# A change to a kernel

A Trainium2 kernel in raw Bass for eight cores. Each change is traced through the code before it is run; then its result is given, and at the end why.

## The inputs

From the reference program:

~~~python
D_MODEL = 1024
BATCH = 32
SEQ = 256
DEPTH = 4
DEC_BATCH = 2
DEC_SEQ = 2048
PAST_LEN = 256
GRID_W = 64
N_HEADS = 8
HEAD_DIM = 64
ATTN_WIDTH = N_HEADS * HEAD_DIM
CONV_WIDTH = D_MODEL // 2
CONV_K = 3
D_FF = 4 * D_MODEL
WIN_R = 8
WIN_C = 16
Q_BLOCK = 128
IN_COLS = 3 * ATTN_WIDTH + 3 * CONV_WIDTH + 2 * D_MODEL
SPLIT_POINTS = (ATTN_WIDTH, 2 * ATTN_WIDTH, 3 * ATTN_WIDTH,
                3 * ATTN_WIDTH + CONV_WIDTH, 3 * ATTN_WIDTH + 2 * CONV_WIDTH,
                3 * ATTN_WIDTH + 3 * CONV_WIDTH, 3 * ATTN_WIDTH + 3 * CONV_WIDTH + D_MODEL)
SCALE = HEAD_DIM ** -0.5
ALPHA = (2.0 * DEPTH) ** 0.25
BETA = (8.0 * DEPTH) ** -0.25
LN_EPS = 1e-5
def setup_inputs(seed: int = 0) -> dict:
    key = jax.random.key(seed)
    ks = jax.random.split(key, 32)
    n = jax.random.normal
    f32 = jnp.float32
    d = D_MODEL
    return {
        'x_prompt': n(ks[0], (BATCH, SEQ, d), f32),
        'x_sample': n(ks[1], (DEC_BATCH, DEC_SEQ, d), f32),
        'cache_k': n(ks[2], (DEC_BATCH, DEPTH, N_HEADS, PAST_LEN, HEAD_DIM), f32),
        'cache_v': n(ks[3], (DEC_BATCH, DEPTH, N_HEADS, PAST_LEN, HEAD_DIM), f32),
        'c': n(ks[4], (DEC_BATCH, d), f32),
        'c_ctx': n(ks[5], (d,), f32),
        'w_mod': n(ks[6], (DEPTH, d, 6 * d), f32) * (0.5 * d ** -0.5),
        'b_mod': n(ks[7], (DEPTH, 6 * d), f32) * 0.01,
        'w_in': n(ks[8], (DEPTH, d, IN_COLS), f32) * d ** -0.5,
        'rpb': n(ks[9], (DEPTH, N_HEADS, 2 * WIN_R - 1, 2 * WIN_C - 1), f32) * 0.5,
        'conv_w': n(ks[10], (DEPTH, CONV_K, CONV_WIDTH), f32) * CONV_K ** -0.5,
        'conv_b': n(ks[11], (DEPTH, CONV_WIDTH), f32) * 0.01,
        'w_attn_proj': n(ks[12], (DEPTH, ATTN_WIDTH, d), f32) * ATTN_WIDTH ** -0.5,
        'w_conv_proj': n(ks[13], (DEPTH, CONV_WIDTH, d), f32) * CONV_WIDTH ** -0.5,
        'w_o': n(ks[14], (DEPTH, d, d), f32) * (BETA * d ** -0.5),
        'ln1_g': 1.0 + 0.01 * n(ks[15], (DEPTH, d), f32),
        'ln1_b': 0.01 * n(ks[16], (DEPTH, d), f32),
        'w1': n(ks[17], (DEPTH, d, D_FF), f32) * d ** -0.5,
        'b1': 0.01 * n(ks[18], (DEPTH, D_FF), f32),
        'w2': n(ks[19], (DEPTH, D_FF, d), f32) * (BETA * D_FF ** -0.5),
        'b2': 0.01 * n(ks[20], (DEPTH, d), f32),
        'ln2_g': 1.0 + 0.01 * n(ks[21], (DEPTH, d), f32),
        'ln2_b': 0.01 * n(ks[22], (DEPTH, d), f32),
    }
~~~

## The kernel

This version passes the check below. Parts that the changes do not touch are left out, as marked.

~~~python
import numpy as np
from contextlib import ExitStack
import concourse.bass as bass
import concourse.mybir as mybir
from concourse.bass_utils import run_bass_kernel_spmd
F32 = mybir.dt.float32
BF16 = mybir.dt.bfloat16
AF = mybir.ActivationFunctionType
ALU = mybir.AluOpType
D = 1024
DEPTH = 4
H = 8
HD = 64
DFF = 4096
INC = 5120
SCALE = HD ** -0.5
ALPHA = (2.0 * DEPTH) ** 0.25
LN_EPS = 1e-5
EPS_P = LN_EPS / (ALPHA * ALPHA)
NEG = -30000.0
NCORES = 8
NKV = 2176
NFULL = 1984
NOUT = 1792
TS = (256, 768, 1280, 0, 1792)
TN = (512, 512, 512, 256, 192)
XOFF = (0, 4096, 8192, 12288, 14336)
ZW = 2032
EZ = 1806
TOP_ROWS = 18
JW = {0: (0, 2), 1: (0, 4), 2: (0, 6), 3: (0, 8), 4: (0, 8), 5: (2, 8), 6: (4, 8), 7: (6, 8)}
TO = {3: 0, 4: 8, 0: 16, 2: 18, 1: 24, 6: 28, 7: 32, 5: 34}
TO_EDGE = {4: 40, 5: 48}
NBLK = 56
QBLK = 14
UNITS = ("A0", "A1", "A2", "A3", "A4", "A5", "U0", "U1", "U2", "U3", "G0", "G1", "G2", "G3", "G4", "G5", "G6", "B0", "B1", "M0", "M1", "M2")
UNITS_OF = {"k": ("A0", "A1"), "v": ("A4", "A2"), "q": ("A3", "A5"), "u": ("A0", "A1"), "cg": ("A4", "A2"),
            "ga0": ("A0", "A1"), "bg": ("A4", "A2"), "ap0": ("A3",), "ga1": ("B0", "B1"), "ap1": ("A5",),
            "gc0": ("A0", "A1"), "cp0": ("A3",), "gc1": ("A4", "A2"), "cp1": ("A5",), "wo": ("U0", "U1", "U2", "U3")}
W1_UNITS = (("A0", "A1", "A4", "A2"), ("U2", "U3", "G0", "G1"))
MOD_UNITS = ("G6", "M0", "M1", "M2")
MOD_AT = 3
W2_UNITS = (("A3", "A5", "U0", "U1"), ("G2", "G3", "G4", "G5"))
NPB, NPT, NSC = 5, 6, 6
DVE_TILES = (2, 3)
SEMS = (("pe_out", "act_out", "dve_out", "pool_out", "const_in", "kv_x_in", "kctx_in", "vctx_in", "mask0", "mask1", "y_out")
        + tuple(f"x_in{t}" for t in range(5)) + tuple(f"spill{t}" for t in range(4))
        + tuple(f"stage{k}" for k in range(NSC)) + tuple("w_" + u for u in UNITS))
CO = {}
# ... lines 50 to 54 left out
NCONST = _at
class Counts:
    def __init__(self, sems, table):
        self.sems, self.table = sems, table
        self.reached, self.events = {}, {}
    def sig(self, sem, *names, by=1):
        self.reached[sem] = self.reached.get(sem, 0) + by
        for n in names:
            self.events[n] = (sem, self.reached[sem])
        return self.sems[sem], by
    def at(self, *name):
        if self.table is None:
            return self.sems["pe_out"], 1
        sem, value = self.table[name]
        return self.sems[sem], value
class Ring:
    def __init__(self, n):
        self.n, self.order, self.place = n, [], {}
    def take(self, *name):
        self.place[name] = len(self.order)
        self.order.append(name)
    def slot(self, *name):
        return self.place[name] % self.n
    def before(self, *name):
        k = self.place[name] - self.n
        return self.order[k] if k >= 0 else None
class Places:
    def __init__(self):
        self.last, self.had, self.where = {}, {}, {}
        self.turn = 0
    def take(self, places, *name):
        self.where[name] = tuple(places)
        self.had[name] = [self.last[p] for p in places if p in self.last]
        for p in places:
            self.last[p] = name
    def rotate(self, *name):
        self.take((self.turn % 7,), *name)
        self.turn += 1
def full_tiles(l):
    return (0, 1, 2, 3, 4) if l == 0 else (0, 1, 2, 3)
def kv_tiles(l):
    return ((0, 512), (1, 512), (2, 512), (3, 256)) + (((4, 384),) if l == 0 else ((4, 256),) if l == 1 else ())
def z_tiles(l):
    return ((0, 512), (1, 512), (2, 512), (3, 256)) + (((4, 224),) if l == 0 else ((4, 32),) if l == 1 else ())
# ... lines 99 to 132 left out
def beats(l):
# ... lines 134 to 148 left out
    for b in range(len(steps)):
        between.append(units[upto * len(units) // total:(upto + share[b]) * len(units) // total])
        upto += share[b]
    return steps, between
def mlp_items(l):
    return [(g, t) for g in range(4) for t in full_tiles(l)]
def mod_halves(l, k):
    j = k - MOD_AT
    return (j // 2, j % 2) if l + 1 < DEPTH and 0 <= j < 24 else None
def plan():
    bank, unit = Places(), Places()
    R = {"p": Ring(NPB), "pt": Ring(NPT), "sc": Ring(NSC)}
    for g in range(4):
# ... lines 162 to 164 left out
    def use(l, w):
        for kh, u in enumerate(UNITS_OF[w]):
            unit.take((u,), w, l, kh)
    def sums(l, which, t):
        bank.rotate("sum", l, which, t)
        bank.rotate("sq", l, which, t)
    def scratch(l, which, t):
        for n in ("mean", "rstd", "nmr"):
            R["sc"].take(n, l, which, t)
# ... lines 174 to 186 left out
    for l in range(DEPTH):
        tiles = full_tiles(l)
        last = tiles[-1]
# ... lines 190 to 244 left out
        for n, t in enumerate(tiles):
            for oc in range(8):
# ... lines 247 to 249 left out
                bank.rotate("wo", l, t, oc)
        def w1(g, t, norm=None):
            for fc in range(8):
                if norm is not None and fc == 4:
                    sums(l, 1, norm)
                    scratch(l, 1, norm)
                bank.rotate("w1", l, g, t, fc)
                R["pt"].take("w1", l, g, t, fc)
        items = mlp_items(l)
# ... lines 259 to 264 left out
            use(l + 1, "k")
            use(l + 1, "v")
            use(l + 1, "q")
        def mod_half(k):
            m = mod_halves(l, k)
            if m:
                unit.take((MOD_UNITS[(2 * m[0] + m[1]) % 4],), "mod", l + 1, *m)
                if m[1] == 0:
                    bank.take((7,), "mod", l + 1, m[0])
        w1(*items[0], last)
        for k, (g, t) in enumerate(items):
            if k + 1 < len(items):
                w1(*items[k + 1])
            mod_half(2 * k)
            for oc in range(8):
                if g == 3 and t != tiles[0] and oc == 4:
                    sums(l, 2, tiles[tiles.index(t) - 1])
                    scratch(l, 2, tiles[tiles.index(t) - 1])
                bank.rotate("w2", l, g, t, oc)
# ... lines 284 to 288 left out
def emit(table):
    nc = bass.Bass("TRN2", target_bir_lowering=False)
    def din(name, shape, dt=F32):
        return nc.dram_tensor(name, list(shape), dt, kind="ExternalInput").ap()
    def dout(name, shape):
        return nc.dram_tensor(name, list(shape), F32, kind="ExternalOutput").ap()
# ... lines 295 to 310 left out
    xs_d = [nc.dram_tensor(f"xs{t}", [128, 8 * TN[t]], F32).ap() for t in range(4)]
    es = ExitStack()
    def sb(name, shape, dt):
        return es.enter_context(nc.sbuf_tensor(name, list(shape), dt))
    X = sb("X", [128, 15872], F32)
    HM = sb("HM", [128, 8, NKV], BF16)
    GK = sb("GK", [128, 14336], BF16)
    ZB = sb("ZB", [128, 8192], BF16)
    QB = sb("QB", [128, 8192], BF16)
    RING = [sb(f"RG{i}", [128, 2048], BF16) for i in range(6)]
    SCR = sb("SCR", [128, NSC * 512], F32)
    PT = [sb(f"PT{i}", [128, 512], BF16) for i in range(NPT)]
    KCX = sb("KCX", [128, 4, 256], BF16)
    VCX = sb("VCX", [128, 1536], BF16)
    MODV = sb("MODV", [128, 2, 48, 2], F32)
    DER = sb("DER", [128, 7, 2, 8], F32)
    CST = sb("CST", [128, NCONST], F32)
    ONES = sb("ONES", [128, 128], BF16)
    SCB = sb("SCB", [128, 8, 2], BF16)
    EPSC = sb("EPSC", [128, 1], F32)
    PS = [es.enter_context(nc.psum_tensor(f"PS{i}", [128, 1024], F32)) for i in range(4)]
    sems = {n: es.enter_context(nc.semaphore("s_" + n)) for n in SEMS}
    XB = X[:, :].bitcast(BF16)
    SC = [SCR[:, 512 * i:512 * (i + 1)] for i in range(NSC)]
    MS = [X[:, 896 * i:896 * (i + 1)] for i in range(2)]
    EM = [XB[:, at_:at_ + 7168].rearrange("p (h f) -> p h f", h=2) for at_ in (3584, 24576)]
    V = XB[:, 10752:10752 + 13056].rearrange("p (c h f) -> p c h f", c=17, h=4)
    KT = GK[:, 0:8704].rearrange("p (h t) -> p h t", h=4)
    PB = [GK[:, 8704 + 1024 * i:8704 + 1024 * (i + 1)].rearrange("p (e n) -> p e n", e=2) for i in range(NPB)]
    GA = GK[:, :].rearrange("p (c t) -> p c t", c=8)
    GE = VCX[:, :].rearrange("p (c t) -> p c t", c=8)
    VCX4 = VCX[:, :].rearrange("p (c h f) -> p c h f", c=2, h=4)
    Z = ZB[:, 0:4 * ZW].rearrange("p (c w) -> p c w", c=4)
    HID = [ZB[:, 4096 * i:4096 * (i + 1)].rearrange("p (c n) -> p c n", c=8) for i in range(2)]
    QA = QB[:, 0:4 * NFULL].rearrange("p (h t) -> p h t", h=4)
    YS2 = QB[:, 0:4096].rearrange("p (c n) -> p c n", c=8)
    XK = QB[:, 0:3072].bitcast(F32).rearrange("p (c n) -> p c n", c=8)
    PLACE = {f"A{i}": RING[i][:, :] for i in range(6)}
# ... lines 349 to 352 left out
    C = Counts(sems, table)
    sig, at = C.sig, C.at
    bank, unit, R = plan()
    def ps(*name):
        b = bank.where[name][0]
        return PS[b // 2][:, (b % 2) * 512:(b % 2) * 512 + 512]
    def wunit(*name):
        return PLACE[unit.where[name][0]].rearrange("p (k n) -> p k n", k=4)
    def wsem(*name):
        return "w_" + unit.where[name][0]
# ... lines 363 to 370 left out
    WIN_COLS = {"q": 0, "k": 512, "v": 1024, "u": 1536, "bg": 2048, "cg": 2560, "ga0": 3072, "ga1": 3584, "gc0": 4096, "gc1": 4608}
    def vslot(chunk):
        return (chunk - 2) % 17
    def zview(cc, t, shift, n=None):
        if t == 4:
            return Z[:, cc, EZ + shift:EZ + shift + (n or 192)]
        if t == 3:
            return Z[:, cc, shift:shift + 256]
        b = 258 * (1 + 2 * t)
        return Z[:, cc, b:b + 516].rearrange("p (s w) -> p s w", w=258)[:, :, shift:shift + 256]
    def like_z(ap, t):
        return ap.rearrange("p (s w) -> p s w", w=256) if t < 3 else ap
    def tensor_program(e):
        def claim(*name):
            for freed in bank.had[name]:
                e.wait_ge(*at("psg_read", *freed))
        def group(name, n, halves, lhs, rhs, part=None, chunks=None):
            if not part:
                claim(*name)
            nk = 4 * len(halves)
            for kc in range(nk) if part is None else range(4 * part, 4 * part + 4):
                w = wunit(*halves[kc // 4])[:, kc % 4, :]
                if chunks:
                    e.wait_ge(*at(*chunks, kc))
                mm = e.matmul(ps(*name)[:, 0:n], lhsT=lhs(w, kc), rhs=rhs(w, kc), start=(kc == 0), stop=(kc == nk - 1))
            return mm
        def loaded(*halves):
            for w in halves:
                e.wait_ge(*at("w", *w))
        def mod_half_group(l, g, half):
            if half == 0:
                for kh in range(2):
                    e.wait_ge(*at("w", "mod", l, g, kh))
                claim("mod", l, g)
            for fl in (2 * half, 2 * half + 1):
                for kc in range(8):
                    mm = e.matmul(ps("mod", l, g)[:, 2 * fl:2 * fl + 2],
                                  lhsT=wunit("mod", l, g, kc // 4)[:, kc % 4, fl * 128:(fl + 1) * 128], rhs=SCB[:, kc, :],
                                  start=(kc == 0), stop=(kc == 7))
            if half:
                mm.then_inc(*sig("pe_out", ("w_read", "mod", l, g, 0), ("w_read", "mod", l, g, 1), ("psg", "mod", l, g)))
        def kv(l, t, n, last, norm):
            wk = [("k", l, 0), ("k", l, 1)]
            wv = [("v", l, 0), ("v", l, 1)]
# ... lines 415 to 418 left out
            for i in range(4):
                mm = group(("k", l, t, i), n, wk, lambda w, kc: w[:, i * 128:(i + 1) * 128], lambda w, kc: HM[:, kc, tok(t, n)],
                           chunks=("h", l, t) if t < 4 and i == 0 else None)
                mm.then_inc(*sig("pe_out", ("psg", "k", l, t, i), *([("w_read",) + w for w in wk] if last and i == 3 else [])))
            if norm is not None:
                ln_sums(l - 1, 2, norm)
            if t == 0:
                loaded(*wv)
            for i in range(n // 128):
                mm = group(("v", l, t, i), 512, wv, lambda w, kc: HM[:, kc, TS[t] + i * 128:TS[t] + (i + 1) * 128], lambda w, kc: w)
                mm.then_inc(*sig("pe_out", ("psg", "v", l, t, i),
                                 *([("w_read",) + w for w in wv] if last and i == n // 128 - 1 else [])))
        def q_group(l, hp, t, last):
            wq = [("q", l, 0), ("q", l, 1)]
            if hp == 0 and t == 0:
                loaded(*wq)
            mm = group(("q", l, hp, t), TN[t], wq, lambda w, kc: w[:, hp * 128:(hp + 1) * 128], lambda w, kc: HM[:, kc, tok(t)])
            mm.then_inc(*sig("pe_out", ("psg", "q", l, hp, t), *([("w_read",) + w for w in wq] if last else [])))
        def z_group(kind, l, cc, t, n, half, first, last):
            wz = [(kind, l, 0), (kind, l, 1)]
            if first:
                loaded(*wz)
            mm = group((kind, l, cc, t), n, wz, lambda w, kc: w[:, cc * 128:(cc + 1) * 128], lambda w, kc: HM[:, kc, tok(t, n)],
                       half)
            if half:
                mm.then_inc(*sig("pe_out", ("psg", kind, l, cc, t), *([("w_read",) + w for w in wz] if last else [])))
# ... lines 445 to 498 left out
        def gates(l):
            tiles = full_tiles(l)
            for rnd, (gn, pn) in enumerate((("ga", "ap"), ("gc", "cp"))):
                for half in range(2):
# ... lines 503 to 505 left out
                    for t in tiles:
                        n = TN[t]
                        end = t == tiles[-1]
                        for ol in range(4):
# ... lines 510 to 527 left out
                            mm = group((pn, l, t, oc), n, wp, lambda w, kc: w[:, ol * 128:(ol + 1) * 128],
                                       lambda w, kc: QA[:, kc, tok(t)] if rnd == 0 else zview(kc, t, 1))
                            mm.then_inc(*sig("pe_out", ("psg", pn, l, t, oc), *([("proj", l, rnd)] if end and oc == 7 else []),
                                             *([("w_read",) + w for w in wp] if end and ol == 3 else [])))
        def wo(l, t, last, norm):
            ww = [[("wo", l, ch * 2 + kh) for kh in range(2)] for ch in range(2)]
            if t == 0:
                loaded(*ww[0], *ww[1])
            e.wait_ge(*at("g1", l, t, 7))
            for oc in range(8):
                if norm is not None and oc == 4:
                    ln_sums(l, 1, norm)
                mm = group(("wo", l, t, oc), TN[t], ww[oc // 4], lambda w, kc: w[:, (oc % 4) * 128:(oc % 4) * 128 + 128],
                           lambda w, kc: g1v(t, kc))
                mm.then_inc(*sig("pe_out", ("psg", "wo", l, t, oc), *([("wo", l, t)] if oc == 7 else []),
                                 *([("w_read",) + w for w in ww[0] + ww[1]] if last and oc == 7 else [])))
        def ln_sums(l, which, t):
            n = TN[t]
            claim("sum", l, which, t)
            claim("sq", l, which, t)
            for c in range(8):
                e.wait_ge(*at("ys", l, which, t, c))
                ys = YS2[:, c, 0:n] if which == 2 else g1v(t, c)
                e.matmul(ps("sum", l, which, t)[:, 0:n], lhsT=ONES[:, :], rhs=HM[:, c, tok(t)], start=(c == 0), stop=(c == 7))
                mm = e.matmul(ps("sq", l, which, t)[:, 0:n], lhsT=ONES[:, :], rhs=ys, start=(c == 0), stop=(c == 7))
            mm.then_inc(*sig("pe_out", ("psg", "sum", l, which, t), ("psg", "sq", l, which, t)))
        def w1(l, g, t, last, norm=None):
            ww = [[("w1", l, g, ch * 2 + kh) for kh in range(2)] for ch in range(2)]
            if t == 0:
                loaded(*ww[0], *ww[1])
            for fc in range(8):
                if norm is not None and fc == 4:
                    ln_sums(l, 1, norm)
                mm = group(("w1", l, g, t, fc), TN[t], ww[fc // 4], lambda w, kc: w[:, (fc % 4) * 128:(fc % 4) * 128 + 128],
                           lambda w, kc: HM[:, kc, tok(t)], chunks=("h2", l, t) if g == 0 and fc == 0 else None)
                mm.then_inc(*sig("pe_out", ("psg", "w1", l, g, t, fc),
                                 *([("w_read",) + w for w in ww[0] + ww[1]] if last and fc == 7 else [])))
        def w2(l, g, t, k, last, norm):
            ww = [[("w2", l, g, ch * 2 + kh) for kh in range(2)] for ch in range(2)]
            if t == 0:
                loaded(*ww[0], *ww[1])
            e.wait_ge(*at("ff", l, g, t, 7))
            for oc in range(8):
                if norm is not None and oc == 4:
                    ln_sums(l, 2, norm)
                mm = group(("w2", l, g, t, oc), TN[t], ww[oc // 4], lambda w, kc: w[:, (oc % 4) * 128:(oc % 4) * 128 + 128],
                           lambda w, kc: HID[k % 2][:, kc, 0:TN[t]])
                mm.then_inc(*sig("pe_out", ("psg", "w2", l, g, t, oc), *([("ff_read", l, k)] if oc == 7 else []),
                                 *([("w_read",) + w for w in ww[0] + ww[1]] if last and oc == 7 else [])))
        def mod_half(l, k):
            m = mod_halves(l, k)
            if m:
                mod_half_group(l + 1, *m)
# ... lines 581 to 585 left out
        for l in range(DEPTH):
# ... lines 587 to 592 left out
                    q_group(l, hp, t, hp == 3 and t == tiles[-1])
            attention(l)
            gates(l)
            for n, t in enumerate(tiles):
                wo(l, t, n == len(tiles) - 1, tiles[n - 1] if n else None)
            items = mlp_items(l)
            w1(l, 0, tiles[0], False, tiles[-1])
            for k, (g, t) in enumerate(items):
                if k + 1 < len(items):
                    w1(l, *items[k + 1], items[k + 1][1] == tiles[-1])
                mod_half(l, 2 * k)
                w2(l, g, t, k, t == tiles[-1], tiles[tiles.index(t) - 1] if g == 3 and t != tiles[0] else None)
                mod_half(l, 2 * k + 1)
        ln_sums(DEPTH - 1, 2, full_tiles(DEPTH - 1)[-1])
    def scalar_program(e):
        def staged(name, n):
            freed = R["sc"].before(*name)
            if freed:
                if freed[0] in "kv":
                    e.wait_ge(*at("stg_out", *freed))
                else:
                    e.wait_ge(*at("sc_read", *freed))
            e.activation(out=sc(*name)[:, 0:n], in_=ps(*name)[:, 0:n], func=AF.Identity).then_inc(
                *sig("act_out", ("stg",) + name))
        def k_evict(l, t, i, n):
            name = ("k", l, t, i)
            e.wait_ge(*at("psg", *name))
            if t < 4:
                staged(name, n)
            e.activation(out=KT[:, i, tok(t, n)], in_=ps(*name)[:, 0:n], func=AF.Identity).then_inc(
                *sig("act_out", ("psg_read",) + name, ("k_in", l, "act")))
        def v_evict(l, t, i):
            name = ("v", l, t, i)
            e.wait_ge(*at("psg", *name))
            if t < 4:
                staged(name, 512)
            if (t, i) in ((0, 0), (1, 3)):
                x = 1 if t == 0 else 2
                e.wait_ge(*(at("spill", l - 1, x) if l else at("h", 0, x)))
            e.activation(out=V[:, vslot(TS[t] // 128 + i), :, :].rearrange("p h (s f) -> p h s f", s=3)[:, :, 0:3:2, :],
                         in_=ps(*name).rearrange("p (h s f) -> p h s f", h=4, s=2), func=AF.Identity).then_inc(
                *sig("act_out", ("psg_read",) + name, ("v_in", l, "act")))
        def load_em(l, hp, n):
            h, qt = n // 4, n % 4
            k = (l, hp * 2 + h, qt)
            e.wait_ge(*at("ms", *k))
            if n == 0 and hp <= 1:
                for x in ((0, 1), (3,))[hp]:
                    e.wait_ge(*(at("spill", l - 1, x) if l else at("h", 0, x)))
                if hp == 1 and l <= 1:
                    e.wait_ge(*at("h", l, 4))
            if n == 0 and hp >= 2:
                e.wait_ge(*at("em_read", l, hp - 2))
            e.activation(out=EM[hp % 2][:, h, qt * QBLK * 64:(qt + 1) * QBLK * 64], in_=MS[n % 2], func=AF.Exp).then_inc(
                *sig("act_out", ("ms_read",) + k, ("em", l, hp)))
# ... lines 648 to 710 left out
        def ybys(l, which, t, c):
            n = TN[t]
            e.wait_ge(*at("x_sum", l, which, t, c))
            if which == 1 and c == 0:
                e.wait_ge(*at("wo", l, t))
            if which == 2 and c == 0 and t != 0:
                ts = full_tiles(l)
                e.wait_ge(*at("psg", "sq", l, 2, ts[ts.index(t) - 1]))
            ys = YS2[:, c, 0:n] if which == 2 else g1v(t, c)
            e.activation(out=HM[:, c, tok(t)], in_=xt(t)[:, c, :], func=AF.Identity).then_inc(*sig("act_out"))
            e.activation(out=ys, in_=xt(t)[:, c, :], func=AF.Square).then_inc(*sig("act_out", ("ys", l, which, t, c)))
        def rstd(l, which, t):
            n = TN[t]
            buf = sc("rstd", l, which, t)
            e.wait_ge(*at("var", l, which, t))
            e.activation(out=buf[:, 0:n], in_=buf[:, 0:n], func=AF.Ln, bias=EPSC[:, 0:1], scale=1.0).then_inc(
                *sig("act_out", ("var_ln", l, which, t)))
            e.wait_ge(*at("var_ln", l, which, t))
            e.activation(out=buf[:, 0:n], in_=buf[:, 0:n], func=AF.Exp, scale=-0.5).then_inc(
                *sig("act_out", ("rstd", l, which, t)))
        def modulated(l, which, t, c):
            k, names = (3, ("h2", l, t)) if which == 1 else (0, ("h", l + 1, t))
            if which == 2 and l + 1 == DEPTH:
                return
            e.wait_ge(*at("x_norm", l, which, t, c))
            e.activation(out=HM[:, c, tok(t)], in_=xt(t)[:, c, :], func=AF.Identity, bias=der(k + 1, t, c),
                         scale=der(k, t, c)).then_inc(*sig("act_out", names + (c,), names))
        def square(l, k, fc):
            g, t = mlp_items(l)[k]
            if fc == 0 and k >= 2:
                e.wait_ge(*at("ff_read", l, k - 2))
            e.wait_ge(*at("relu", l, g, t, fc))
            e.activation(out=HID[k % 2][:, fc, 0:TN[t]], in_=pt("w1", l, g, t, fc)[:, 0:TN[t]], func=AF.Square).then_inc(
                *sig("act_out", ("ff", l, g, t, fc), ("pt_read", "w1", l, g, t, fc)))
        def mlp(l):
            tiles = full_tiles(l)
            nt = len(tiles)
            for n, t in enumerate(tiles):
                for c in range(8):
                    ybys(l, 1, t, c)
                    if n >= 2:
                        modulated(l, 1, tiles[n - 2], c)
                if n:
                    rstd(l, 1, tiles[n - 1])
            for c in range(8):
                square(l, 0, c)
                modulated(l, 1, tiles[nt - 2], c)
            rstd(l, 1, tiles[-1])
            for c in range(8):
                square(l, 1, c)
                modulated(l, 1, tiles[-1], c)
            items = mlp_items(l)
            for k, (g, t) in enumerate(items):
                n = tiles.index(t)
                end = k + 1 == len(items)
                if not end and k >= 1:
                    for c in range(8):
                        square(l, k + 1, c)
                        if g == 3 and n >= 2:
                            modulated(l, 2, tiles[n - 2], c)
                if g == 3:
                    for c in range(8):
                        ybys(l, 2, t, c)
                        if n >= 2 and end:
                            modulated(l, 2, tiles[n - 2], c)
                    if n:
                        rstd(l, 2, tiles[n - 1])
        def ln_tail(l):
            tiles = full_tiles(l)
            kvt = kv_tiles(l + 1) if l + 1 < DEPTH else ()
            for n in range(max(2, len(kvt))):
                if n == 1:
                    rstd(l, 2, tiles[-1])
                for c in range(10):
                    if c < 8 and n < len(kvt):
                        kv_evict(l + 1, n, c)
                    if c >= 2 and n < 2:
                        modulated(l, 2, tiles[len(tiles) - 2 + n], c - 2)
                if n < min(4, len(kvt)):
                    load_em(l + 1, 0, 2 * n)
                    load_em(l + 1, 0, 2 * n + 1)
        def kv_evict(l, n, c):
            kvt = kv_tiles(l)
            t, nk = kvt[n]
            if t in DVE_TILES:
                return
            if c < 4:
                k_evict(l, t, c, nk)
            elif c - 4 < nk // 128:
                v_evict(l, t, c - 4)
# ... lines 801 to 814 left out
    def vector_program(e):
        def mod_in(l, g):
            e.wait_ge(*at("psg", "mod", l, g))
            b0 = CO["bmod"] + l * 48 + g * 4
            e.tensor_tensor(out=MODV[:, l % 2, g * 4:g * 4 + 4, :], in0=ps("mod", l, g)[:, 0:8].rearrange("p (f k) -> p f k", k=2),
                            in1=CST[:, b0:b0 + 4].unsqueeze(2).to_broadcast([128, 4, 2]), op=ALU.add).then_inc(
                *sig("dve_out", ("modv", l, g), ("psg_read", "mod", l, g)))
        def modv(l, k):
            return MODV[:, l % 2, k * 8:(k + 1) * 8, :].rearrange("p c k -> p k c")
        def both(name, l):
            return CST[:, CO[name] + l * 8:CO[name] + (l + 1) * 8].unsqueeze(1).to_broadcast([128, 2, 8])
# ... lines 826 to 843 left out
        def derive_next(l):
            e.wait_ge(*at("modv", l, 3))
            e.tensor_scalar_add(out=DER[:, 0, :, :], in0=modv(l, 1), scalar1=1.0).then_inc(*sig("dve_out", ("sc1", l)))
            e.wait_ge(*at("sc1", l))
            if l == 0:
                e.tensor_scalar_add(out=DER[:, 1, :, :], in0=modv(l, 0), scalar1=0.0).then_inc(*sig("dve_out", ("der_h", l)))
            else:
                e.tensor_tensor(out=DER[:, 1, :, :], in0=DER[:, 0, :, :], in1=both("l2b", l - 1), op=ALU.mult).then_inc(
                    *sig("dve_out", ("b_sc1", l)))
                e.tensor_tensor(out=DER[:, 0, :, :], in0=DER[:, 0, :, :], in1=both("l2g", l - 1), op=ALU.mult).then_inc(
                    *sig("dve_out"))
                e.wait_ge(*at("b_sc1", l))
                e.tensor_tensor(out=DER[:, 1, :, :], in0=DER[:, 1, :, :], in1=modv(l, 0), op=ALU.add).then_inc(
                    *sig("dve_out", ("der_h", l)))
            e.wait_ge(*at("der_h", l))
# ... lines 859 to 923 left out
        def kv_evict(l):
            for t in DVE_TILES:
                n = TN[t]
                if l and t == 2:
                    e.wait_ge(*at("spill", l - 1, t))
                for w, i in [("k", i) for i in range(4)] + [("v", i) for i in range(n // 128)]:
                    name = (w, l, t, i)
                    cols = n if w == "k" else 512
                    freed = R["sc"].before(*name)
                    if freed:
                        e.wait_ge(*at(*(("stg_out",) if freed[0] in "kv" else ("sc_read",)), *freed))
                    e.wait_ge(*at("psg", *name))
                    e.tensor_copy(out=sc(*name)[:, 0:cols], in_=ps(*name)[:, 0:cols]).then_inc(*sig("dve_out", ("stg",) + name))
                    if w == "k":
                        e.tensor_copy(out=KT[:, i, tok(t)], in_=ps(*name)[:, 0:n]).then_inc(
                            *sig("dve_out", ("psg_read",) + name, ("k_in", l, "dve")))
                    else:
                        e.tensor_copy(out=V[:, vslot(TS[t] // 128 + i), :, :].rearrange("p h (s f) -> p h s f", s=3)[:, :, 0:3:2, :],
                                      in_=ps(*name).rearrange("p (h s f) -> p h s f", h=4, s=2)).then_inc(
                            *sig("dve_out", ("psg_read",) + name, ("v_in", l, "dve")))
# ... lines 944 to 958 left out
        def gates(l):
# ... lines 960 to 977 left out
            for half in range(2):
                for t in tiles:
                    n = TN[t]
                    for ol in range(4):
# ... lines 982 to 992 left out
                        e.tensor_tensor(out=g1v(t, oc), in0=g1v(t, oc), in1=tmp[:, 0:n], op=ALU.add).then_inc(
                            *sig("dve_out", ("g1", l, t, oc), ("pt_read", "gconv", l, t, oc)))
        def residual(l, which, name, t, oc, kind, after=None):
            if after:
                e.wait_ge(*at(*after))
            e.wait_ge(*at("psg", *name))
            e.scalar_tensor_tensor(out=xt(t)[:, oc, :], in0=ps(*name)[:, 0:TN[t]], scalar=der(kind, t, oc), in1=xt(t)[:, oc, :],
                                   op0=ALU.mult, op1=ALU.add).then_inc(
                *sig("dve_out", ("x_sum", l, which, t, oc), ("psg_read",) + name, ("x_acc",) + name))
        def ln_chain(l, which, t):
            n = TN[t]
            mean, var, sq = (sc(x, l, which, t)[:, 0:n] for x in ("mean", "rstd", "nmr"))
            for x in ("mean", "rstd", "nmr"):
                freed = R["sc"].before(x, l, which, t)
                if freed and freed[0] in "kv":
                    e.wait_ge(*at("stg_out", *freed))
            e.wait_ge(*at("psg", "sum", l, which, t))
            e.tensor_scalar_mul(out=mean, in0=ps("sum", l, which, t)[:, 0:n], scalar1=1.0 / D).then_inc(
                *sig("dve_out", ("mean", l, which, t), ("psg_read", "sum", l, which, t)))
            e.wait_ge(*at("mean", l, which, t))
            e.tensor_tensor(out=sq, in0=mean, in1=mean, op=ALU.mult).then_inc(*sig("dve_out", ("mean_sq", l, which, t)))
            e.wait_ge(*at("mean_sq", l, which, t))
            e.scalar_tensor_tensor(out=var, in0=ps("sq", l, which, t)[:, 0:n], scalar=1.0 / D, in1=sq, op0=ALU.mult,
                                   op1=ALU.subtract).then_inc(
                *sig("dve_out", ("var", l, which, t), ("psg_read", "sq", l, which, t)))
        def ln_shift(l, which, t):
            n = TN[t]
            mean, rs, nmr = (sc(x, l, which, t)[:, 0:n] for x in ("mean", "rstd", "nmr"))
            e.wait_ge(*at("rstd", l, which, t))
            e.scalar_tensor_tensor(out=nmr, in0=mean, scalar=-1.0, in1=rs, op0=ALU.mult, op1=ALU.mult).then_inc(
                *sig("dve_out", ("nmr", l, which, t), ("sc_read", "mean", l, which, t)))
        def ln_apply(l, which, t, c):
            n = TN[t]
            x = xt(t)[:, c, :]
            if c == 0:
                ln_shift(l, which, t)
            e.tensor_tensor(out=x, in0=x, in1=sc("rstd", l, which, t)[:, 0:n], op=ALU.mult).then_inc(
                *sig("dve_out", ("x_rstd", l, which, t, c), ("sc_read", "rstd", l, which, t)))
            e.wait_ge(*at("x_rstd", l, which, t, c))
            e.tensor_tensor(out=x, in0=x, in1=sc("nmr", l, which, t)[:, 0:n], op=ALU.add).then_inc(
                *sig("dve_out", ("x_norm", l, which, t, c), ("sc_read", "nmr", l, which, t)))
        def relu(l, g, t, fc):
            freed = R["pt"].before("w1", l, g, t, fc)
            if freed:
                e.wait_ge(*at("pt_read", *freed))
            e.wait_ge(*at("psg", "w1", l, g, t, fc))
            e.tensor_scalar(out=pt("w1", l, g, t, fc)[:, 0:TN[t]], in0=ps("w1", l, g, t, fc)[:, 0:TN[t]],
                            scalar1=cst("b1", l * 32 + g * 8 + fc), scalar2=0.0, op0=ALU.add, op1=ALU.max).then_inc(
                *sig("dve_out", ("relu", l, g, t, fc), ("psg_read", "w1", l, g, t, fc)))
        def mod_turn(l, k):
            m = mod_halves(l, k)
            if m and m[1]:
                mod_in(l + 1, m[0])
        def mlp(l):
            tiles = full_tiles(l)
            nt = len(tiles)
            items = mlp_items(l)
            for n, t in enumerate(tiles):
                e.wait_ge(*at("x_back", l, t))
                for c in range(8):
                    residual(l, 1, ("wo", l, t, c), t, c, 2)
                    if n >= 2:
                        ln_apply(l, 1, tiles[n - 2], c)
                    if n and c == 5:
                        ln_chain(l, 1, tiles[n - 1])
            for c in range(8):
                relu(l, *items[0], c)
                ln_apply(l, 1, tiles[nt - 2], c)
                if c == 5:
                    ln_chain(l, 1, tiles[-1])
            for c in range(8):
                relu(l, *items[1], c)
                ln_apply(l, 1, tiles[-1], c)
            for k, (g, t) in enumerate(items):
                n = tiles.index(t)
                if k + 1 < len(items) and k >= 1:
                    for c in range(8):
                        relu(l, *items[k + 1], c)
                        if g == 3 and n >= 2:
                            ln_apply(l, 2, tiles[n - 2], c)
                for oc in range(8):
                    after = ("x_next", l, 1, t, oc) if g == 0 else ("x_acc", "w2", l, g - 1, t, oc)
                    residual(l, 2, ("w2", l, g, t, oc), t, oc, 5, after)
                    if oc == 3:
                        mod_turn(l, 2 * k)
                    if g == 3 and n >= 2 and k + 1 == len(items):
                        ln_apply(l, 2, tiles[n - 2], oc)
                    if g == 3 and n and oc == 5:
                        ln_chain(l, 2, tiles[n - 1])
                if g == 3 and n == 0 and l + 1 < DEPTH:
                    derive_next(l + 1)
            for c in range(8):
                ln_apply(l, 2, tiles[nt - 2], c)
            ln_chain(l, 2, tiles[-1])
            for c in range(8):
                ln_apply(l, 2, tiles[-1], c)
        e.memset(ONES[:, :], 1.0).then_inc(*sig("dve_out"))
        e.memset(EPSC[:, :], EPS_P).then_inc(*sig("dve_out", ("ones",)))
# ... lines 1091 to 1110 left out
    def gpsimd_program(e):
        def load(wd, l, r0, c0, *name):
            for freed in unit.had[name]:
                e.wait_ge(*at("w_read", *freed))
            e.dma_start(out=wunit(*name), in_=wd[l, r0:r0 + 512, c0:c0 + 512].rearrange("(k p) n -> p k n", p=128)).then_inc(
                *sig(wsem(*name), ("w",) + name, by=16))
        def load_in(l, w):
            for kh in range(2):
                load(win_d, l, kh * 512, WIN_COLS[w], w, l, kh)
        def load_ctx(l):
            e.dma_start(out=KCX[:, :, :], in_=kctx_d[l]).then_inc(*sig("kctx_in", ("kctx", l), by=16))
            e.dma_start(out=VCX[:, :].rearrange("p (c n) -> p c n", c=2), in_=vctx_d[l]).then_inc(
                *sig("vctx_in", ("vctx", l), by=16))
        def affine(l, which, t):
            if which == 2 and t == 4:
                return
            for c in range(8):
                if which == 1:
                    g, b, after = cst("l1g", l * 8 + c), der(6, t, c), ("h2", l, t, c)
                else:
                    g, b = cst("l2g", l * 8 + c), cst("l2b", l * 8 + c)
                    after = ("h", l + 1, t, c) if l + 1 < DEPTH else ("x_norm", l, 2, t, c)
                e.wait_ge(*at(*after))
                e.tensor_scalar(out=xt(t)[:, c, :], in0=xt(t)[:, c, :], scalar1=g, scalar2=b, op0=ALU.mult, op1=ALU.add).then_inc(
                    *sig("pool_out", ("x_next", l, which, t, c)))
        def load_mod(l, g, kh):
            load(wmod_d, l, kh * 512, g * 512, "mod", l, g, kh)
        def mod_half(l, k):
            m = mod_halves(l, k)
            if m:
                load_mod(l + 1, *m)
# ... lines 1142 to 1150 left out
        for l in range(DEPTH):
# ... lines 1152 to 1173 left out
            def load_w1(g):
                for ch in range(2):
                    for kh in range(2):
                        load(w1_d, l, kh * 512, g * 1024 + ch * 512, "w1", l, g, ch * 2 + kh)
            def load_w2(g):
                for ch in range(2):
                    for kh in range(2):
                        load(w2_d, l, g * 1024 + kh * 512, ch * 512, "w2", l, g, ch * 2 + kh)
            load_w1(0)
            nt = len(tiles)
            for t in tiles[:nt - 2]:
                affine(l, 1, t)
            load_w2(0)
            affine(l, 1, tiles[nt - 2])
            e.wait_ge(*at("psg", "sq", l, 1, tiles[-1]))
            load_w1(1)
            load_w2(1)
            if l + 1 < DEPTH:
                load_ctx(l + 1)
            affine(l, 1, tiles[-1])
            for k in range(-3, 2 * len(items)):
                if k == 2 * nt - 3:
                    load_w1(2)
                if k == 2 * nt - 1:
                    load_w2(2)
                if k == 4 * nt - 3:
                    load_w1(3)
                if k == 4 * nt - 1:
                    load_w2(3)
                mod_half(l, k + 4)
            if l + 1 < DEPTH:
                for w in ("k", "v", "q"):
                    load_in(l + 1, w)
            for t in tiles:
                affine(l, 2, t)
    def sync_program(e):
        def kv_out(l, t):
            for w in "kv":
                for i in range(4 if w == "k" else TN[t] // 128):
                    k = R["sc"].slot(w, l, t, i)
                    e.wait_ge(*at("stg", w, l, t, i))
                    if w == "k":
                        e.dma_start(out=kT_o[l, i * 128:(i + 1) * 128, tok(t)], in_=SC[k][:, 0:TN[t]]).then_inc(
                            *sig(f"stage{k}", ("stg_out", w, l, t, i), by=16))
                    else:
                        e.dma_start(out=v_o[l, TS[t] + i * 128:TS[t] + (i + 1) * 128, :], in_=SC[k][:, :]).then_inc(
                            *sig(f"stage{k}", ("stg_out", w, l, t, i), by=16))
        def spill(l, t):
            e.wait_ge(*at("x_next", l, 2, t, 7))
            e.dma_start(out=xs_d[t][:, :], in_=X[:, XOFF[t]:XOFF[t] + 8 * TN[t]]).then_inc(
                *sig(f"spill{t}", ("spill", l, t), by=16))
        def tables(l, hp, first, count):
            for n in range(first, first + count):
                k = (l, hp * 2 + n // 4, n % 4)
                if hp == 0 and n == 0:
                    e.wait_ge(*(at("spill", l - 1, 0) if l else at("h", 0, 0)))
                if hp or n >= 2:
                    m = hp * 8 + n - 2
                    e.wait_ge(*at("ms_read", l, m // 4, m % 4))
                e.dma_start(out=MS[n % 2], in_=mtab_d[l, k[1], :, k[2] * QBLK * 64:(k[2] + 1) * QBLK * 64]).then_inc(
                    *sig(f"mask{n % 2}", ("ms",) + k, by=16))
        def back(l, t):
            src = x_d[t] if l == 0 or t == 4 else xs_d[t]
            if l:
                e.wait_ge(*at("spill", l - 1, t))
            e.dma_start(out=X[:, XOFF[t]:XOFF[t] + 8 * TN[t]], in_=src[:, :]).then_inc(
                *sig(f"x_in{t}", ("x_back", l, t), by=16))
# ... lines 1241 to 1272 left out
        for k in range(NSC):
            last = [n for n in R["sc"].order if R["sc"].slot(*n) == k and n[0] in "kv"][-1]
            e.wait_ge(*at("stg_out", *last))
    with nc.Block() as block:
        @block.tensor
        def _(e):
            tensor_program(e)
        @block.scalar
        def _(e):
            scalar_program(e)
        @block.vector
        def _(e):
            vector_program(e)
        @block.gpsimd
        def _(e):
            gpsimd_program(e)
        @block.sync
        def _(e):
            sync_program(e)
    es.close()
    return nc, C.events
def build_program():
    _, table = emit(None)
    return emit(table)[0]
def _pc(v, nchunk):
    Ld = v.shape[0]
    return np.ascontiguousarray(v.reshape(Ld, nchunk, 128).transpose(2, 0, 1).reshape(128, Ld * nchunk))
def _tiled(x):
    n = x.shape[0]
    return np.ascontiguousarray(x.reshape(n, 8, 128).transpose(2, 1, 0).reshape(128, 8 * n))
# ... lines 1303 to 1312 left out
    for c, (j0, j1), at, base in places:
# ... lines 1314 to 1332 left out
_NC_CACHE = {}
_HOOK = {}
def kernel(x_prompt, x_sample, cache_k, cache_v, c, c_ctx, w_mod, b_mod, w_in, rpb, conv_w, conv_b,
# ... lines 1336 to 1343 left out
    for core in range(NCORES):
# ... lines 1345 to 1387 left out
    R = res.results
    def tokens(core):
        y = np.empty((NOUT, D), np.float32)
        for t in range(4):
            y[TS[t]:TS[t] + TN[t]] = R[core][f"y{t}"].reshape(128, 8, TN[t]).transpose(2, 1, 0).reshape(TN[t], D)
        return y
# ... lines 1394 to 1398 left out
    for core in range(NCORES):
# ... lines 1400 to 1412 left out
~~~

## The check

Each version is built for the chip and then run in the instruction-level simulator with its race detector on. The run must end, and the outputs must be finite and agree with the reference within bounds. A version can fail by a data race, a semaphore race, a deadlock, NaN or inf, wrong values, a read of memory that it has not written, or a refusal by the build. The simulator fills memory that was never written with NaN and refuses most reads of bytes that still belong to an earlier tile.

## Change 1, to the kernel above

~~~diff
--- before.py
+++ after.py
@@ -38,8 +38,8 @@
             "ga0": ("A0", "A1"), "bg": ("A4", "A2"), "ap0": ("A3",), "ga1": ("B0", "B1"), "ap1": ("A5",),
             "gc0": ("A0", "A1"), "cp0": ("A3",), "gc1": ("A4", "A2"), "cp1": ("A5",), "wo": ("U0", "U1", "U2", "U3")}
 W1_UNITS = (("A0", "A1", "A4", "A2"), ("U2", "U3", "G0", "G1"))
-MOD_UNITS = ("G6", "M0", "M1", "M2")
-MOD_AT = 3
+MOD_UNITS = ("M1", "M2", "G6", "M0")
+MOD_AT = 4
 W2_UNITS = (("A3", "A5", "U0", "U1"), ("G2", "G3", "G4", "G5"))
 NPB, NPT, NSC = 5, 6, 6
 DVE_TILES = (2, 3)
@@ -152,6 +152,20 @@
     return steps, between
 def mlp_items(l):
     return [(g, t) for g in range(4) for t in full_tiles(l)]
+def norm_blocks(nt):
+    blocks = [("wo", n) for n in range(2, nt)] + [("w1", 0), ("w1", 1)]
+    for k in range(nt - 1):
+        blocks += [("w2", k), ("w1", k + 2)]
+    halves = [(j, 4 * h) for j in range(nt) for h in range(2)]
+    out = {blocks[0]: halves[0:2]}
+    for b, h in zip(blocks[1:], halves[2:]):
+        out[b] = [h]
+    return out
+def norm_chunks(nt, block, c):
+    halves = norm_blocks(nt).get(block, [])
+    if len(halves) == 2:
+        return [(halves[c // 4][0], halves[c // 4][1] + c % 4)]
+    return [(j, c0 + c) for j, c0 in halves if c < 4]
 def mod_halves(l, k):
     j = k - MOD_AT
     return (j // 2, j % 2) if l + 1 < DEPTH and 0 <= j < 24 else None
@@ -745,34 +759,39 @@
         def mlp(l):
             tiles = full_tiles(l)
             nt = len(tiles)
+            items = mlp_items(l)
+            def norm_beside(block, c):
+                for j, chunk in norm_chunks(nt, block, c):
+                    modulated(l, 1, tiles[j], chunk)
             for n, t in enumerate(tiles):
                 for c in range(8):
                     ybys(l, 1, t, c)
-                    if n >= 2:
-                        modulated(l, 1, tiles[n - 2], c)
+                    norm_beside(("wo", n), c)
                 if n:
                     rstd(l, 1, tiles[n - 1])
             for c in range(8):
                 square(l, 0, c)
-                modulated(l, 1, tiles[nt - 2], c)
+                norm_beside(("w1", 0), c)
             rstd(l, 1, tiles[-1])
             for c in range(8):
                 square(l, 1, c)
-                modulated(l, 1, tiles[-1], c)
-            items = mlp_items(l)
+                norm_beside(("w1", 1), c)
             for k, (g, t) in enumerate(items):
                 n = tiles.index(t)
                 end = k + 1 == len(items)
                 if not end and k >= 1:
                     for c in range(8):
                         square(l, k + 1, c)
-                        if g == 3 and n >= 2:
+                        norm_beside(("w1", k + 1), c)
+                        if g == 3 and n >= 2 and c < 4:
                             modulated(l, 2, tiles[n - 2], c)
+                for c in range(8):
+                    norm_beside(("w2", k), c)
                 if g == 3:
                     for c in range(8):
                         ybys(l, 2, t, c)
-                        if n >= 2 and end:
-                            modulated(l, 2, tiles[n - 2], c)
+                        if n >= 2 and c < 4:
+                            modulated(l, 2, tiles[n - 2], c if end else 4 + c)
                     if n:
                         rstd(l, 2, tiles[n - 1])
         def ln_tail(l):
@@ -781,11 +800,13 @@
             for n in range(max(2, len(kvt))):
                 if n == 1:
                     rstd(l, 2, tiles[-1])
-                for c in range(10):
+                for c in range(12):
+                    if n == 0 and c < 4:
+                        modulated(l, 2, tiles[-3], 4 + c)
                     if c < 8 and n < len(kvt):
                         kv_evict(l + 1, n, c)
-                    if c >= 2 and n < 2:
-                        modulated(l, 2, tiles[len(tiles) - 2 + n], c - 2)
+                    if c >= 4 and n < 2:
+                        modulated(l, 2, tiles[len(tiles) - 2 + n], c - 4)
                 if n < min(4, len(kvt)):
                     load_em(l + 1, 0, 2 * n)
                     load_em(l + 1, 0, 2 * n + 1)
@@ -1047,40 +1068,47 @@
             tiles = full_tiles(l)
             nt = len(tiles)
             items = mlp_items(l)
+            def norm_beside(block, c):
+                for j, chunk in norm_chunks(nt, block, c):
+                    ln_apply(l, 1, tiles[j], chunk)
             for n, t in enumerate(tiles):
                 e.wait_ge(*at("x_back", l, t))
                 for c in range(8):
                     residual(l, 1, ("wo", l, t, c), t, c, 2)
-                    if n >= 2:
-                        ln_apply(l, 1, tiles[n - 2], c)
+                    norm_beside(("wo", n), c)
                     if n and c == 5:
                         ln_chain(l, 1, tiles[n - 1])
             for c in range(8):
                 relu(l, *items[0], c)
-                ln_apply(l, 1, tiles[nt - 2], c)
+                norm_beside(("w1", 0), c)
                 if c == 5:
                     ln_chain(l, 1, tiles[-1])
             for c in range(8):
                 relu(l, *items[1], c)
-                ln_apply(l, 1, tiles[-1], c)
+                norm_beside(("w1", 1), c)
             for k, (g, t) in enumerate(items):
                 n = tiles.index(t)
-                if k + 1 < len(items) and k >= 1:
+                end = k + 1 == len(items)
+                if not end and k >= 1:
                     for c in range(8):
                         relu(l, *items[k + 1], c)
-                        if g == 3 and n >= 2:
+                        norm_beside(("w1", k + 1), c)
+                        if c == 3:
+                            mod_turn(l, 2 * k - 1)
+                        if g == 3 and n >= 2 and c < 4:
                             ln_apply(l, 2, tiles[n - 2], c)
                 for oc in range(8):
                     after = ("x_next", l, 1, t, oc) if g == 0 else ("x_acc", "w2", l, g - 1, t, oc)
                     residual(l, 2, ("w2", l, g, t, oc), t, oc, 5, after)
-                    if oc == 3:
-                        mod_turn(l, 2 * k)
-                    if g == 3 and n >= 2 and k + 1 == len(items):
-                        ln_apply(l, 2, tiles[n - 2], oc)
+                    norm_beside(("w2", k), oc)
+                    if g == 3 and n >= 2 and oc < 4:
+                        ln_apply(l, 2, tiles[n - 2], oc if end else 4 + oc)
                     if g == 3 and n and oc == 5:
                         ln_chain(l, 2, tiles[n - 1])
                 if g == 3 and n == 0 and l + 1 < DEPTH:
                     derive_next(l + 1)
+            for c in range(4, 8):
+                ln_apply(l, 2, tiles[nt - 3], c)
             for c in range(8):
                 ln_apply(l, 2, tiles[nt - 2], c)
             ln_chain(l, 2, tiles[-1])
@@ -1181,17 +1209,21 @@
                         load(w2_d, l, g * 1024 + kh * 512, ch * 512, "w2", l, g, ch * 2 + kh)
             load_w1(0)
             nt = len(tiles)
-            for t in tiles[:nt - 2]:
-                affine(l, 1, t)
+            affine(l, 1, tiles[0])
             load_w2(0)
-            affine(l, 1, tiles[nt - 2])
+            affine(l, 1, tiles[1])
             e.wait_ge(*at("psg", "sq", l, 1, tiles[-1]))
             load_w1(1)
             load_w2(1)
             if l + 1 < DEPTH:
                 load_ctx(l + 1)
+            for t in tiles[2:-1]:
+                affine(l, 1, t)
+            e.wait_ge(*at("h2", l, tiles[-1], 7))
+            for k in range(-4, 0):
+                mod_half(l, k + 5)
             affine(l, 1, tiles[-1])
-            for k in range(-3, 2 * len(items)):
+            for k in range(2 * len(items)):
                 if k == 2 * nt - 3:
                     load_w1(2)
                 if k == 2 * nt - 1:
@@ -1200,7 +1232,7 @@
                     load_w1(3)
                 if k == 4 * nt - 1:
                     load_w2(3)
-                mod_half(l, k + 4)
+                mod_half(l, k + 5)
             if l + 1 < DEPTH:
                 for w in ("k", "v", "q"):
                     load_in(l + 1, w)
~~~

### Trace

1. Hunks in diff order.
 - `MOD_UNITS` is rotated and `MOD_AT` goes from 3 to 4: weight units G6/M0/M1/M2 and their `w_` semaphores, bank 7 timing.
 - New `norm_blocks` and `norm_chunks`: decide which half of a tile's first norm goes beside which block.
 - Scalar `mlp`: `modulated(l, 1, ...)` follows `norm_beside`; second-norm chunks are split in halves.
 - Scalar `ln_tail`: loop of 12, with chunks 4..7 of `tiles[-3]` first.
 - Vector `mlp`: `ln_apply` moves the same way (X, SC slots); `mod_turn` moves to the relu loop.
 - Pool: `affine` order, a wait on `("h2", l, tiles[-1], 7)`, mod loads shifted to `k + 5`.

2. `MOD_AT`. Half j runs at k = j + 4, so k = 4..27. On PE, `mod_half(l, 2k-1)` follows `w2` of item k-1 and precedes `w1` of item k+1. The new `mod_turn(l, 2 * k - 1)` sits in relu of item k+1, after that PE group. `m[1]` is 1 when 2k-5 is odd, always so. The last, k = 14, is below the final item (15 or 19). `derive_next` prints a wait for `("modv", l, 3)`: j = 7, 2k-1 = 11, k = 6, ahead of item 3·nt (12 or 15). The rest of derive is left out.

3. `norm_blocks` by hand.
 - nt = 4: wo2 gets tile 0 whole; wo3: 1a; w1 0: 1b; w1 1: 2a; w2 0: 2b; w1 2: 3a; w2 1: 3b.
 - nt = 5 (layer 0): wo2 gets tile 0 whole; wo3: 1a; wo4: 1b; w1 0: 2a; w1 1: 2b; w2 0: 3a; w1 2: 3b; w2 1: 4a; w1 3: 4b.
 A lone half runs at c = 0..3; `a` is chunks 0..3 and `b` is 4..7. All halves are placed.

4. Does each `w1` find its `h2`? With nt = 5, item 3 (tile 3) has its norm in w2 0 and w1 2, and Vector's relu of item 3 is at k = 2, after both. Tile 4 is finished in the w1 3 block, and relu of item 4 comes at k = 3. With nt = 4, tile 2 ends in w2 0 before relu of item 2, and tile 3 ends in w2 1 before relu of item 3. No cycle here.

5. Pool order. `affine` of tiles 0 and 1 feeds `x_next` to residuals of items 0 and 1. `tiles[2:-1]` need `h2` made no later than w1 2, which waits for nothing from them. `h2` of the last tile, chunk 7, comes in w1 3 (nt = 5) or w2 1 (nt = 4). PE reaches its first mod group at k = 4, after issuing `w1` of item 3, so the Pool wait is met and the mod loads follow. Loads begin with `mod_half(1)`, and j = 0, 1 are issued in the loop's k = -1 and 0. No cycle among printed waits. Which bytes the M units occupy is left out.

6. Scratch slots. `NSC` is 6 and `scratch` takes three names per norm (`mean`, `rstd`, `nmr`), so in the first norm chain j reuses the slots of chain j-2. Question: is every `ln_apply` of tile j-2 done before `ln_chain` of tile j? `ln_chain` waits only `if freed and freed[0] in "kv"`; a freed `("mean", l, 1, t)` gets no wait of its own, so the last `ln_apply` of tile j-2 must come ahead of it in Vector's program, where Vector's waits on its own `x_rstd` and `mean` events cover those reads.
 nt = 4: chain 2 at wo3, c = 5, with tile 0 finished in wo2. Chain 3 at w1 0, c = 5, with 1b finished at c = 3 of that loop. This closes.

7. nt = 5. Chain 2 is at wo3, c = 5: tile 0 is done. Chain 3 is at wo4, c = 5: 1b is done at c = 3. Chain 4 is `if c == 5: ln_chain(l, 1, tiles[-1])` in the w1 0 loop. At that moment only 2a is applied; 2b comes in the w1 1 loop.
 Chain 4 writes `mean`, `sq` (the nmr slot) and `var` (the rstd slot) over tile 2's three slots, in columns 0..191. Tile 2 is 512 wide. Then `ln_apply(l, 1, 2, 4)` reads `sc("rstd", l, 1, 2)` and `sc("nmr", l, 1, 2)`, now partly tile 4's variance or rstd and its squared mean. The ring count holds because `plan` is unchanged and its `w1` takes `scratch(l, 1, norm)` at `fc == 4`; staging takes start with "k" or "v" and are not printed in this phase. Some lines of the wo part of `plan` are left out; the chain order is fixed by the printed call order.

8. Is there also an unordered pair? Scalar runs `rstd(l, 1, tiles[-1])` after the w1 0 loop: `e.wait_ge(*at("var", l, which, t))`, then Ln and Exp in place on that slot. The only Vector event it needs is `var`, at c = 5 of w1 0, so Vector's later reads of the slot are not before the write.
 Conversely, does Vector wait for something after the Exp? In w1 1, at c = 0, `relu` waits for `pt_read` of the entry six places earlier. Item 1's fc 0..3 gives item 0's fc 2..5, squares that Scalar issues before `rstd`. Its `psg` wait is for item 1's matmuls, which need `h2` of tile 1, also earlier. `ln_apply` with chunk 4..7 skips `ln_shift`, the only place that waits on `("rstd", ...)`, and then for tile 2's own old event.
 So Vector's read in `in1=sc("rstd", l, which, t)[:, 0:n]` for chunks 4..7 and Scalar's Ln/Exp writes on columns 0..191 have nothing between them. The Trainium skill's architecture page says that engines synchronize only through semaphores and that unsynced concurrent access is a real hazard. This holds in layer 0, before any output is compared.

9. Second norm. Tile n-2 takes chunks 0..3 in relu and 4..7 at `oc < 4`, ahead of the chain at `oc == 5`, whose slots are those of tile n-3. On the final item, chunks 0..3 of tile nt-3 run at `oc < 4`, chunks 4..7 right after, and `ln_chain(l, 2, tiles[-1])` later still. Scalar follows the same order in `ln_tail`. This closes.

10. Weighing. Layer 0's chain of tile 4 takes tile 2's scratch slots with half of tile 2 still to be normed. That gives wrong values on every schedule, but also, in the same place, Vector's reads against Scalar's in-place Ln and Exp with no wait between them. The race detector meets the latter during the run, before the comparison. No printed wait makes a deadlock. Forecast: a data race on the SCR slot, with wrong values as the second possibility.

Verdict before the run: it fails with a data race (chance of passing: 3 in 100).

### Result

The version failed with a data race.

~~~text
RaceCondition: Single-core race (core 0)
READ(SCR) without proper synchronization with prior op WRITE(SCR) which is Activation instruction #419, but this READ is only synchronized with Activation instructions through #411.
Prior Instruction I-27037 : ACT Activation out=[dt.float32@SCR_set+2560:[[3072, 128], [1, 192]]] in=[dt.float32@SCR_set+2560:[[3072, 128], [1, 192]], dt.float32@EPSC_set:[[1, 128], [1, 1]], 1, 0] func=ActivationFunctionType.Ln  update:S[s_act_out]++1
Current Instruction I-32792 : DVE TensorTensor out=[dt.float32@X_set+10240:[[15872, 128], [1, 512]]] in=[dt.float32@X_set+10240:[[15872, 128], [1, 512]], dt.float32@SCR_set+2560:[[3072, 128], [1, 512]]] op=AluOpType.mult  update:S[s_dve_out]++1
~~~

## Trying a fix

Steps 7 and 8 found this fault. Activation #419 is tile 4's Ln on slot 5 (`SCR_set+2560`, 192 columns); DVE `I-32792` reads tile 2's 512-wide rstd there, synchronized only through #411. Tile 2 must be normed before that chain; giving `wo` 3 all of tile 1 supplies this.

~~~diff
--- before.py
+++ after.py
@@ -158,6 +158,7 @@
         blocks += [("w2", k), ("w1", k + 2)]
     halves = [(j, 4 * h) for j in range(nt) for h in range(2)]
-    out = {blocks[0]: halves[0:2]}
-    for b, h in zip(blocks[1:], halves[2:]):
+    whole = nt - 3
+    out = {blocks[i]: halves[2 * i:2 * i + 2] for i in range(whole)}
+    for b, h in zip(blocks[whole:], halves[2 * whole:]):
         out[b] = [h]
     return out
~~~

With five tiles, `wo` 4 now takes 2a and `w1` 0 takes 2b at c = 0..3, before the chain at c = 5. Tile 1 ends in `wo` 3, before chain 3. Four tiles keep their placement. Every `h2` comes no later than before, so no new cycle appears. The rotated `MOD_UNITS` with `MOD_AT` = 4 rest on left-out placements and could hide a second fault over the scratch bytes. Chance of passing: 77 in 100.

The patched version failed with a data race.

~~~text
RaceCondition: Single-core race (core 0)
READ(SCR) without proper synchronization with prior op WRITE(SCR) which is DVE instruction #1714, but this READ is only synchronized with DVE instructions through #1710.
Prior Instruction I-35723 : DVE TensorScalarPtr out=[dt.float32@SCR_set:[[3072, 128], [1, 512]]] in=[dt.float32@PS0_set:[[1024, 128], [1, 512]], 0.0009765625] op0=AluOpType.mult reverse0=False op1=AluOpType.bypass reverse1=False apply_transpose=False is_tensor_scalar_addr=False is_scalar_tensor_tensor=False is_tensor_tensor_scan=False negate_second_output=False  update:S[s_dve_out]++1
Current Instruction I-13946 :  PE Matmult out=[dt.float32@PS3_set+516:[[1024, 128], [1, 2]]] in=[dt.bfloat16@SCB_set+8:[[16, 128], [1, 2]], dt.bfloat16@SCR_set+256:[[6144, 128], [1, 128]]] start_tensor_calc=False stop_tensor_calc=False tile_size=(128, 128) tile_position=(0, 0) 
~~~

### A second try, on top of the first

The first fault is gone; one it hid shows. PE reads `SCR_set+256` in bf16, unit M0, with `SCB_set+8` (kc 4) into `PS3_set+516` (fl 2): the second half of an odd group. DVE #1714 writes a mean to slot 0. In a four-tile layer, `MOD_AT` = 4 puts j = 23 at 27, after `w2` of item 13; group 11's kh 1 lies in M0. Vector starts tile 0's second chain at `oc == 5` of item 13. If residual 5 is #1713, residual 2 is #1710, exactly the bank that `w2` oc 7 claims seven turns later. `MOD_AT` = 3 ended at 26, before that `w2`. Vector must wait for group 11 before the first such chain; this keeps the new mod timing, and later chains follow in order.

~~~diff
--- before.py
+++ after.py
@@ -1106,4 +1106,6 @@
                         ln_apply(l, 2, tiles[n - 2], oc if end else 4 + oc)
                     if g == 3 and n and oc == 5:
+                        if n == 1 and l + 1 < DEPTH:
+                            e.wait_ge(*at("psg", "mod", l + 1, 11))
                         ln_chain(l, 2, tiles[n - 1])
                 if g == 3 and n == 0 and l + 1 < DEPTH:
~~~

The semaphore of group 11's last matmul now comes before every second-norm write to SCR. PE needs Vector only through residual 2 to finish `w2` of item 13, and the second mod half claims no bank, so the wait closes no cycle. In layer 0 the group is already past, and the last layer skips the wait. A third fault could still lie in left-out placements or derivations. Chance of passing: 84 in 100.

The patched version passed the check.

The pass confirms both repairs together: tile 2 is fully normed before chain 4, and Vector waits for group 11 before its second-norm writes. The first hunk alone failed; the second was not run alone, and the patched version was not run on a chip. The patch cures both faults. It gives up the half-by-half spread of tile 1 in layer 0 and Vector's freedom to start that chain early. For tile 2, the sums, chain and `rstd` of tile 4 could perhaps move to `w1` 1 instead.

## Why change 1 failed

First fault. The rule comes from the code: `SCR` has `NSC` = 6 slots and each norm takes three, so the first norm of `tiles[j]` reuses the slots of that of `tiles[j-2]`, and `ln_chain` waits only for freed names in "kv". Vector's order must finish tile j-2 first. Before change 1, all of tile 2 was normed beside `wo` of tile 4.

Second fault. A modulation weight unit shares bytes with `SCR`, while `ln_chain` waits for no `w_read`. Both halves of a group read both of its `kh` units, so neither unit is free before the second half ends. Before change 1, PE's order protected this: the last half preceded the `w2` whose outputs Vector consumes ahead of the chain.

On a chip, the first fault gives wrong values whatever Scalar's timing, since Vector itself overwrites 192 columns of tile 2's statistics before reading them. The second depends on timing: the mean may land before or after PE has read the weights.

The trace in hindsight. The forecast of a data race was right. Step 8 decided it, with only item 0's early squares waited for, and step 7 supplied the cause. One clause is false, without effect on the verdict: step 5 says that loads begin with `mod_half(1)`, but with `MOD_AT` = 4 that call gives j = -3 and loads nothing. The first load is `mod_half(4)`, j = 0, at k = -1 of the new short loop, and j = 1 follows at k = 0 of the main loop.

The result settles the doubt of step 10: the race is met before the comparison. The wrong values named there as second follow from the code but were not run on their own.

The trace missed a second fault. Step 2 had the range k = 4..27 right but did not set k = 27 against the chain of item 13 in a four-tile layer. Step 5 left the bytes of the M units open. The message of the first try shows PE reading a kh 1 unit at the start of `SCR`; the placement lines are left out, but only group 11, whose kh 1 unit is M0, is read after `w2` of item 13. Step 9 closed the second norm by comparing norm slots alone, without those weights. In the patched version chain 4 follows chunk 7 of tile 2, and the first second-norm chain follows group 11.

To carry over. When a change splits or delays the uses of a ring slot, recount for every tile count whether the last use still precedes the next writer of that slot, especially where the writer waits only for some kinds of previous holder. Count every other tenant of those bytes as well, such as weights read by another engine.
